# A change to a kernel

A Trainium2 kernel in Tile. Each change is traced through the code before it is run; then its result is given, and at the end why.

## The inputs

From the reference program:

~~~python
D_MODEL = 1024
BATCH = 1
SEQ = 1024
DEPTH = 2
CTX_LEN = 256
GRID_W = 64
HEAD_DIM = 64
DN_HEADS = 4
GA_HEADS = 4
GA_KV_HEADS = 2
WA_HEADS = 4
WA_KV_HEADS = 2
FT_GROUPS = 4
FT_GROUP_DIM = 64
D_MIX = (DN_HEADS + GA_HEADS + WA_HEADS) * HEAD_DIM + FT_GROUPS * FT_GROUP_DIM
DN_DIM = DN_HEADS * HEAD_DIM
DN_COLS = 4 * DN_DIM + 4 * DN_HEADS
GA_COLS = (GA_HEADS + 2 * GA_KV_HEADS) * HEAD_DIM
WA_COLS = (WA_HEADS + 2 * WA_KV_HEADS) * HEAD_DIM
FT_COLS = FT_GROUPS * FT_GROUP_DIM
IN_COLS = DN_COLS + GA_COLS + WA_COLS + FT_COLS
CONV_W = 3
DN_CHUNK = 64
Q_BLOCK = 128
WINDOW = 128
ROPE_THETA = 10000.0
FFN_HIDDEN = 256 * math.ceil(8 * D_MODEL / (3 * 256))
N_MOD = 6
EPS = 1e-6
NEG_INF = -1e30
kernel_name = 'hybrid_dit_deltanet_gqa_window_fourier'
_drawn_inputs = setup_inputs
def setup_inputs(seed: int = 0) -> dict:
    key = jax.random.key(seed)
    ks = jax.random.split(key, 22)
    f32 = jnp.float32
    def normal(k, shape, scale):
        return jax.random.normal(k, shape, f32) * scale
    def gain(k, shape):
        return 1.0 + 0.02 * jax.random.normal(k, shape, f32)
    dt = jnp.exp(jax.random.uniform(ks[11], (DEPTH, 2, DN_HEADS), f32, math.log(1e-3), math.log(1e-1)))
    return {
        'x': normal(ks[0], (BATCH, SEQ, D_MODEL), 1.0),
        'c': normal(ks[1], (BATCH, D_MODEL), 1.0),
        'ctx': normal(ks[2], (BATCH, CTX_LEN, D_MODEL), 1.0),
        'c_ctx': normal(ks[3], (D_MODEL,), 1.0),
        'norm1_g': gain(ks[4], (DEPTH, D_MODEL)),
        'norm2_g': gain(ks[5], (DEPTH, D_MODEL)),
        'w_ada': normal(ks[6], (DEPTH, D_MODEL, N_MOD * D_MODEL), 0.5 * D_MODEL ** -0.5),
        'b_ada': normal(ks[7], (DEPTH, N_MOD * D_MODEL), 0.01),
        'w_in': normal(ks[8], (DEPTH, D_MODEL, IN_COLS), D_MODEL ** -0.5),
        'dn_conv_w': normal(ks[9], (DEPTH, CONV_W, 3 * DN_DIM), CONV_W ** -0.5),
        'dn_A_log': jnp.log(jax.random.uniform(ks[10], (DEPTH, 2, DN_HEADS), f32, 1.0, 16.0)),
        'dn_dt_bias': dt + jnp.log(-jnp.expm1(-dt)),
        'dn_norm_g': gain(ks[12], (DEPTH, HEAD_DIM)),
        'ga_q_norm': gain(ks[13], (DEPTH, HEAD_DIM)),
        'ga_k_norm': gain(ks[14], (DEPTH, HEAD_DIM)),
        'wa_q_norm': gain(ks[15], (DEPTH, HEAD_DIM)),
        'wa_k_norm': gain(ks[16], (DEPTH, HEAD_DIM)),
        'wa_sink': normal(ks[17], (DEPTH, WA_HEADS), 0.5),
        'w_out': normal(ks[18], (DEPTH, D_MIX, D_MODEL), D_MIX ** -0.5),
        'w_ffn_gate': normal(ks[19], (DEPTH, D_MODEL, FFN_HIDDEN), D_MODEL ** -0.5),
        'w_ffn_up': normal(ks[20], (DEPTH, D_MODEL, FFN_HIDDEN), D_MODEL ** -0.5),
        'w_ffn_down': normal(ks[21], (DEPTH, FFN_HIDDEN, D_MODEL), FFN_HIDDEN ** -0.5),
    }
def setup_inputs(seed=0):
    import zlib
    import numpy as np
    out = dict(_drawn_inputs(seed))
    spreads = {}
    factors = {'ctx': 3.663,
     'norm1_g': 8.0,
     'norm2_g': 6.386,
     'b_ada': 3.875,
     'dn_norm_g': 8.0,
     'ga_q_norm': 8.0,
     'ga_k_norm': 8.0,
     'wa_q_norm': 8.0,
     'wa_k_norm': 8.0,
     'wa_sink': 8.0}
    for name, (base, spread) in spreads.items():
        noise = np.random.default_rng([zlib.crc32(name.encode()), seed]).standard_normal(out[name].shape)
        drawn = base * np.exp(spread * noise) if base else spread * noise
        out[name] = jnp.asarray(drawn.astype(out[name].dtype))
    for name, factor in factors.items():
        out[name] = (out[name] * factor).astype(out[name].dtype)
    return out
~~~

## The kernel

This version passes the check below. Parts that the changes do not touch are left out, as marked.

~~~python
# ... lines 1 to 5 stand in the diff
from concourse import mybir
F32 = mybir.dt.float32
F32R = mybir.dt.float32r
BF16 = mybir.dt.bfloat16
AF = mybir.ActivationFunctionType
ALU = mybir.AluOpType
AX = mybir.AxisListType
# ... lines 13 to 17 left out
L = 2
# ... lines 19 to 21 left out
NB = (512, 512, 256)
CT = 2
# ... lines 24 to 27 left out
CFG = dict(u4=21, z4=4, o4=2, y4=3, u8=2, w=8, s2=6, k1=4)
class Kern:
    def __init__(self, ctx, tc, ins, out, dbg=None):
        self.tc, self.nc, self.ins, self.out = tc, tc.nc, ins, out
        self.dbg = dbg or {}
        nc = tc.nc
        self.V, self.A, self.G, self.T, self.S = nc.vector, nc.scalar, nc.gpsimd, nc.tensor, nc.sync
        self.pool = ctx.enter_context(tc.tile_pool(name="sb", bufs=1))
        self.pp = ctx.enter_context(tc.tile_pool(name="ps", bufs=1, space=PSUM))
        self.dp = ctx.enter_context(tc.tile_pool(name="dr", bufs=1, space=DRAM))
        self.n = 0
        self.bufs = dict(CFG)
# ... lines 40 to 48 left out
    def u8(self, dt=F32, name="u8"):
        return self.t("u8", [128, 2048], dt)
    def s2(self, dt=F32):
        return self.t("s2", [128, 512], dt)
    def u4(self, dt=F32):
        return self.t("u4", [128, 1024], dt)
    def z4(self, dt=F32):
        return self.t("z4", [128, 1024], dt)
    def k1(self, dt=F32):
        return self.t("k1", [128, 256], dt)
    def w(self, dt=F32):
        return self.t("w", [128, 1088], dt)
# ... lines 61 to 63 left out
    def ps(self):
        return self.pp.tile([128, 512], F32, name=self.nm("b1"), tag="b1", bufs=5)
    def d1(self):
        return self.pp.tile([128, 512], F32, name=self.nm("d1"), tag="d1", bufs=1)
    def d2(self):
        return self.pp.tile([128, 2, 512], F32, name=self.nm("d2"), tag="d2", bufs=1)
# ... lines 70 to 86 left out
    def after(self, i, o):
        self.tc.add_manual_dep(i.ins, o.ins.name, mybir.DependencyInfo(
            mybir.DependencyClass.NoSync, mybir.DependencyReason.DATA), reason="table set")
    def tt(self, out, a, b, op, eng=None):
        return (eng or self.V).tensor_tensor(out=out, in0=a, in1=b, op=op)
    def stt(self, out, a, s, b, o0, o1):
        return self.V.scalar_tensor_tensor(out=out, in0=a, scalar=s, in1=b, op0=o0, op1=o1)
    def mm(self, out, l, r, start=True, stop=True):
        return self.T.matmul(out, l, r, start=start, stop=stop)
    def split(self, src, hi, lo, lo_eng=None):
        self.A.copy(hi, src)
        self.tt(lo, src, hi.bitcast(F32), ALU.subtract, lo_eng)
    def wload(self, src, n, lo_eng=None):
        raw, hi, lo = self.w(), self.w(F32R), self.w(F32R)
        self.S.dma_start(out=raw[:, :n], in_=src)
        self.split(raw[:, :n], hi[:, :n], lo[:, :n], lo_eng or self.G)
        return hi, lo
    def consts(self):
        i = self.ins
        self.cst = self.one([128, NCST])
        self.S.dma_start(out=self.cst, in_=i["cst"])
        self.bcst = self.one([128, NBCST], BF16)
        self.S.dma_start(out=self.bcst, in_=i["bcst"])
# ... lines 110 to 112 left out
        self.blk = c[:, CBK:CBK + 128]
# ... lines 114 to 129 left out
        for l in range(L):
            p = self.one([128, NPAR])
            self.S.dma_start(out=p, in_=i["par"][l])
            self.par.append(p)
        cc = self.one([128, 16])
        self.S.dma_start(out=cc, in_=i["cc"])
        self.cs = self.one([128, 8, 32])
        self.V.memset(self.cs, 0.0)
        self.act(self.cs[:, :, 0:2], cc.rearrange("p (k r) -> p k r", r=2), AF.Silu)
        self.eps, self.ln8 = self.one([128, 1]), self.one([128, 1])
        self.V.memset(self.eps, EPS)
        self.V.memset(self.ln8, -math.log(8.0))
        self.nea = []
        for l in range(L):
            n = self.one([128, 8])
            self.act(n, self.par[l][:, PAL:PAL + 8], AF.Exp)
            self.V.tensor_scalar(out=n, in0=n, scalar1=-1.0, scalar2=None, op0=ALU.mult)
            self.nea.append(n)
        self.sk8 = []
        for l in range(L):
            n = self.one([128, 4])
            self.V.tensor_scalar(out=n, in0=self.par[l][:, PSK:PSK + 4], scalar1=8.0, scalar2=None, op0=ALU.mult)
# ... lines 152 to 168 stand in the diff
        mod = self.mod[l]
        ba = self.par[l][:, PBA + md * 8:PBA + md * 8 + 8].rearrange("p (g j) -> p g j", g=4)
        for r in range(2):
            self.tt(mod[:, r, md, :].rearrange("p (g j) -> p g j", g=4), pv[:, :, :, r], ba, ALU.add)
        if md in (1, 4):
            w = 0 if md == 1 else 1
# ... lines 175 to 180 stand in the diff
            t = self.u8(dt).rearrange("p (k n) -> p k n", n=n)
            return [t[:, k, :] for k in range(8)], [t]
        per = 1024 // n
        ts = [self.t((tags or {}).get(j, "u4"), [128, 1024], dt).rearrange("p (k n) -> p k n", n=n) for j in range(8 // per)]
        return [ts[k // per][:, k % per, :] for k in range(8)], ts
    def xload(self, blk, src):
        x, ts = self.act_tiles(blk, tags=({0: "z4", 1: "z4", 2: "o4", 3: "o4"}, {}, {0: "z4", 1: "z4"})[blk])
        for j, t in enumerate(ts):
# ... lines 189 to 205 stand in the diff
                self.act(ss, x[k], AF.Square)
            else:
# ... lines 208 to 213 stand in the diff
        self.act(rs, ps, AF.Ln, scale=1.0 / D, bias=self.eps)
        self.act(rs, rs, AF.Exp, scale=-0.5)
        for k in range(8):
            t = self.s2()[:, :n]
# ... lines 218 to 224 stand in the diff
        ks = list(ks)
        for j, k in enumerate(ks):
            a, b = first and j == 0, last and j == len(ks) - 1
            self.mm(ps, wh(k), xh(k), a, False)
# ... lines 229 to 232 left out
    def ffn_hidden(self, l, i, blks, h):
        g_ = self.wk(self.wload(self.ins["wg"][l, i], 1024))
        u_ = self.wk(self.wload(self.ins["wu"][l, i], 1024))
        out = {}
        hd = self.u8(F32R)
        for b in blks:
            n = NB[b]
            x = (lambda k, b=b: h[b][0][k], lambda k, b=b: h[b][1][k])
            if b == CT:
                p = self.ps()
                pg, pu = p[:, :n], p[:, n:]
                hc = self.s2(F32R)
# ... lines 245 to 250 left out
            sg = self.s2()[:, :n]
            self.act(sg, pg, AF.Silu)
            self.tt(sg, sg, pu, ALU.mult)
            self.split(sg, *out[b], self.V)
        return out
    def ffn_down(self, l, i, blks, hid, x, last):
        d_ = self.wk(self.wload(self.ins["wd"][l, i], 1024))
        gate = self.mod[l][:, :, 5, :]
        c = 0
        for b in blks:
            for m in range(8):
                if c % 4 == 0:
                    two = self.d2()
                pd = (two[:, 0, :], two[:, 1, :], self.d1() if c % 4 == 2 else None,
                      self.ps() if c % 4 == 3 else None)[c % 4][:, :NB[b]]
                c += 1
                self.mm(pd, d_[0](m), hid[b][0], True, False)
                self.mm(pd, d_[0](m), hid[b][1], False, False)
                self.mm(pd, d_[1](m), hid[b][0], False, True)
                self.stt(x[b][m], pd, gate[:, int(b == CT), m:m + 1], x[b][m], ALU.mult, ALU.add)
                if last is not None:
# ... lines 272 to 284 stand in the diff
        for b in blks:
            ps = self.ps()[:, :NB[b]]
            self.fm(ps, w, (lambda k: h[b][0][k], lambda k: h[b][1][k]))
            evict(b, ps)
    def proj_tm(self, l, g, blks, h, evict, ab=(), bg=None):
        cols = 272 if g == 0 else 256
        src = self.ins["wt0"][l] if g == 0 else self.ins["wt"][l, g - 1]
        ws = [self.wload(src[kh], 4 * cols) for kh in range(2)]
        ws = [[t[:, :4 * cols].rearrange("p (k c) -> p k c", c=cols) for t in w] for w in ws]
        for b in blks:
            n = 16 if b in ab else cols
            for j in range(NB[b] // 128):
                ps = self.ps()[:, :n]
                sl = slice(j * 128, (j + 1) * 128)
                for k in range(8):
                    wh, wl = ws[k // 4][0][:, k % 4, :n], ws[k // 4][1][:, k % 4, :n]
                    xh, xl = h[b][0][k][:, sl], h[b][1][k][:, sl]
                    self.mm(ps, xh, wh, k == 0, False)
                    self.mm(ps, xh, wl, False, False)
                    self.mm(ps, xl, wh, False, k == 7)
                evict(b, j, ps)
                if bg:
                    bg()
    def dn_new(self, lat, l, with_o):
        s = Seq()
        s.lat, s.l, s.with_o = lat, l, with_o
        s.T, s.blks = (8, (0, 1)) if lat else (2, (CT,))
        s.ab = self.t("ab", [128, 8, 16])
        if lat:
            kq = {(a, b): self.u4().rearrange("p (j n) -> p j n", j=2) for b in range(2) for a in range(2)}
            vt = {b: self.u4().rearrange("p (a n) -> p a n", a=2) for b in range(2)}
            s.kqb = lambda a, b: kq[a, b]
            s.vtb = lambda a, b: vt[b][:, a, :]
        else:
            kq = self.u4().rearrange("p (a j n) -> p a j n", a=2, j=2)
            vv = self.u4()
            vt = vv[:, :512].rearrange("p (a n) -> p a n", a=2)
            s.o4 = [vv[:, 512:].rearrange("p (t c) -> p t c", c=256)]
            S = self.u4().rearrange("p (d s i) -> p d s i", d=2, i=64)
# ... lines 324 to 326 left out
        s.kq = lambda a, t: s.kqb(a, t // 4 if lat else CT)[:, :, (t % 4) * 128:(t % 4 + 1) * 128]
# ... lines 328 to 334 left out
        self.act(dst, ps, AF.Copy, scale=w[:, 1:2])
# ... lines 336 to 354 left out
        ps = self.d1()[:, :n]
        self.mm(ps, self.blk, sq)
        self.act(rs, ps, AF.Ln, bias=self.eps)
        self.act(rs, rs, AF.Exp, scale=-0.5, bias=self.ln8 if j == 1 else 0.0)
        self.tt(x, x, rs, ALU.mult)
    def dn_gates(self, s):
        T, par = s.T, self.par[s.l]
        ab = s.ab[:, :T, :]
# ... lines 363 to 367 left out
        self.V.tensor_scalar(out=u[:, :, 8:16], in0=ab[:, :, 8:16], scalar1=-1.0, scalar2=None, op0=ALU.mult)
# ... lines 369 to 373 left out
        G = sm("g_g")
        self.tt(G, u[:, :, 0:8], bc(self.nea[s.l]), ALU.mult)
        ps = self.d1()
# ... lines 377 to 379 left out
        s.G, s.BC, s.KD = G, sm("g_bc"), sm("g_kd")
# ... lines 381 to 390 left out
        pt = self.d1()[:, :T * 8].rearrange("p (t c) -> p t c", c=8)
# ... lines 392 to 403 left out
    def dn_gram(self, s, t):
# ... lines 405 to 410 left out
        ps = self.d1()
# ... lines 412 to 418 left out
        for c in range(2):
            cs = slice(64 * c, 64 * c + 64)
            for a in range(2):
                for e in range(2):
                    er = slice(64 * e, 64 * e + 64)
                    kq = s.kq(a, t)
# ... lines 425 to 443 left out
        self.S.dma_start(out=s.dr[t][:, :, 0:n], in_=ki[:, :, 0:n])
        self.S.dma_start(out=s.dr[t][:, :, 512:], in_=v.unsqueeze(1).broadcast_to([128, 2, 256]))
    def dn_solve(self, s):
        ns = 4 * s.T
        V = self.V
        zs = []
        xt = self.z4().rearrange("p (s i) -> p s i", i=32)
        for d in range(2):
            z = self.z4().rearrange("p (a b) -> p a b", a=32)
            for q in range(4):
                r = slice(32 * q, 32 * q + 32)
                cb = slice(32 * (q % 2), 32 * (q % 2) + 32)
                src = s.S[d][r, :ns, cb]
                if ns < 32:
                    src = src.unsqueeze(1).broadcast_to([32, 32 // ns, ns, 32]).rearrange("p r s i -> p i r s")
                else:
                    src = src.rearrange("p s i -> p i s")
# ... lines 461 to 488 left out
        vt = self.z4().rearrange("p (s i) -> p s i", i=32)
        for s0 in range(0, ns, 16):
# ... lines 491 to 508 left out
            for c in range(2):
                for d in range(2):
                    o = slice(64 * c + 32 * d, 64 * c + 32 * d + 32)
                    cb = slice(32 - 32 * d, 64 - 32 * d)
                    self.A.copy(s.S[d][o, s0:s0 + n, cb], px[o])
    def dn_scan(self, s):
        T, nj = s.T, 2 if s.with_o else 1
        if s.lat:
            s.o4 = [self.t("o4", [128, 1024]).rearrange("p (t c) -> p t c", c=256) for _ in range(2)]
        slot = lambda j: s.o4[j // 4][:, j % 4, :]
        half = [slice(0, 64), slice(64, 128)]
        for i in range(2 * T):
            ch = (i, 2 * T - 1 - i)
            Z = self.z4()
            kd, it, v, w = (Z[:, 256 * k:256 * k + 256] for k in range(4))
            for d in range(2):
                R = half[ch[d] % 2]
                src = s.dr[ch[d] // 2][R, d, :]
                if s.with_o:
                    self.S.dma_start(out=Z[R, :768], in_=src)
                else:
                    self.S.dma_start(out=kd[R], in_=src[:, :256])
                    self.S.dma_start(out=v[R], in_=src[:, 512:])
# ... lines 532 to 546 stand in the diff
            for h in range(4):
                hs = slice(64 * h, 64 * h + 64)
                for d in range(2):
                    R = half[ch[d] % 2]
                    self.mm(pv[R, hs], s.S[d][R, 4 * (ch[d] // 2) + h, :], v[R, hs])
            vh = self.k1()
            self.act(vh, pv[:, :256], AF.Copy, scale=-1.0)
            pn = self.d2()
            for a in range(2):
                for d in range(2):
                    R, cs = half[ch[d] % 2], slice(128 * a, 128 * a + 128)
                    self.mm(pn[:, d, cs], kd[R, cs], vh[R, cs])
            if cur is not None:
                sg = self.k1().rearrange("p (d a v) -> p d a v", d=2, a=2)
                for e in range(2):
                    r = half[e]
                    self.tt(sg[r], cur[r, :, :, r], s.GE[r, i].unsqueeze(3).broadcast_to([64, 2, 2, 64]), ALU.mult, self.G)
            for e in range(2):
                r = half[e]
                p4 = pn[r, :, 0:256].rearrange("p d (a c) -> p d a c", a=2)[:, :, :, r]
                if cur is None:
                    self.V.tensor_copy(new[r, :, :, r], p4)
# ... lines 569 to 571 left out
            if s.with_o:
                for h in range(4):
                    hs = slice(64 * h, 64 * h + 64)
                    for d in range(2):
                        R = half[ch[d] % 2]
# ... lines 577 to 588 left out
    def dn_out(self, s, zd, y):
        par, T, n = self.par[s.l], s.T, min(4, s.T)
        for G, o4 in enumerate(s.o4):
            sq = self.z4()[:, :256 * n]
            of = o4.rearrange("p t c -> p (t c)")
            self.tt(sq, of, of, ALU.mult, self.G)
            ms = self.t("ms", [128, 16])[:, :4 * n]
            h64 = lambda ap: ap.rearrange("p (h i) -> p h i", i=64)
            self.V.tensor_reduce(out=ms, in_=h64(sq), axis=AX.X, op=ALU.add)
            self.act(ms, ms, AF.Ln, scale=1.0 / 64, bias=self.eps)
            self.act(ms, ms, AF.Exp, scale=-0.5)
            self.tt(h64(of), h64(of), ms.unsqueeze(2).broadcast_to([128, 4 * n, 64]), ALU.mult, self.G)
            p = self.d2()
            for a in range(2):
                for j in range(n):
                    self.T.transpose(p[:, a, 128 * j:128 * j + 128], o4[:, j, 128 * a:128 * a + 128], self.ident)
            for a in range(2):
                q = p[:, a, :128 * n].rearrange("p (u q i) -> p u q i", q=4, i=64)
                for k in range(2):
                    b = s.blks[k] if s.lat else CT
                    c = y(0, a, b).rearrange("p (c i) -> p c i", i=64)
                    c = (c[:, ::-1] if k else c)[:, n * G:n * G + n]
                    for v in range(2):
                        src = q[:, :, (0, 3)[v] if k == 0 else 1 + v, :]
                        self.act(c[:, v::2], src, AF.Copy, scale=par[:, PDG:PDG + 1])
            yield
        for b in s.blks:
            for a in range(2):
                z = self.z4()[:, :NB[b]]
                self.S.dma_start(out=z, in_=zd[a, b])
                yy = y(0, a, b)
                self.tt(yy, yy, z, ALU.mult, self.G)
        yield
    def rsqrt_small(self, ms, scale):
        sh = list(ms.shape)
        v, y = self.t("rv", [128, 8])[:, :sh[1]], self.t("ry", [128, 8])[:, :sh[1]]
        self.V.tensor_scalar(out=v, in0=ms, scalar1=scale, scalar2=EPS, op0=ALU.mult, op1=ALU.add)
# ... lines 626 to 629 left out
        self.V.tensor_scalar(out=v, in0=v, scalar1=-0.5, scalar2=1.5, op0=ALU.mult, op1=ALU.add)
        self.tt(ms, y, v, ALU.mult)
    def qk_norm(self, l, ps, nh, gi, t, xn, sw, out):
# ... lines 633 to 636 left out
        self.V.tensor_reduce(out=ms, in_=h3(sw), axis=AX.X, op=ALU.add)
# ... lines 638 to 648 left out
        for k in range(2):
            self.tt(s4[:, :, k], x4[:, :, 1 - k], sin, ALU.mult)
        h2 = lambda ap: ap.rearrange("p (h f) -> p h f", f=32)
        self.tt(h2(xn), h2(xn), cos, ALU.mult)
        o4 = out.rearrange("p (h s f) -> p h s f", s=2, f=32)
        for k in range(2):
            self.tt(o4[:, :, k], x4[:, :, k], s4[:, :, k], ALU.add if k else ALU.subtract)
    def q_evict(self, l, g):
        def f(b, j, ps):
            if g == 0:
                self.A.copy(self.ab[b][:, j, :], ps[:, 0:16])
                if ps.shape[1] == 16:
                    return
                ps = ps[:, 16:272]
            x, o = self.s2(), self.s2()
            self.qk_norm(l, ps, 4, 2 * g, None if b == CT else 4 * b + j, x[:, :256], x[:, 256:], o[:, :256])
            self.S.dma_start(out=self.qd[l, g, b][:, j, :], in_=o[:, :256])
        return f
    def kv_evict(self, l, g):
        def f(b, j, ps):
            x, o = self.s2(), self.s2()
            self.A.copy(o[:, 128:256], ps[:, 128:256])
            self.qk_norm(l, ps[:, 0:128], 2, 2 * g + 1, None if b == CT else 4 * b + j, x[:, :128], x[:, 128:256],
# ... lines 672 to 679 stand in the diff
            vr = self.s2()[:, :nt * 128].rearrange("p (t c) -> p t c", t=nt)
            for u in range(2):
                self.S.dma_start(out=kr[:, :, :, u, :], in_=self.kvd[l, g, b][:, :, 0:128].rearrange(
                    "p t (h i) -> p t h i", h=2))
            self.S.dma_start(out=vr, in_=self.kvd[l, g, b][:, :, 128:256])
            if b == CT:
# ... lines 686 to 692 stand in the diff
            for j in range(0, nt, 2):
                ps = self.ps().rearrange("p (h n) -> p h n", h=2)
                for jj in range(2):
                    for h in range(2):
                        self.T.transpose(ps[:, h, jj * 128:(jj + 1) * 128], kr[:, j + jj, h].rearrange("p u i -> p (u i)"),
                                         self.ident)
                sl = slice(j * 128, (j + 2) * 128)
                self.A.copy(k1[0:64, :, sl], ps[0:64])
# ... lines 701 to 715 stand in the diff
            self.S.dma_start(out=qr[:, :, u, :], in_=self.qd[l, g, b][:, j, :].rearrange("p (h i) -> p h i", h=4))
        ps = self.ps()
        for h in range(4):
            self.T.transpose(ps[:, h * 128:(h + 1) * 128], qr[:, h].rearrange("p u i -> p (u i)"), self.ident)
        qt = self.u4(F32R)
        q1, q2 = qt[:, :512], qt[:, 512:]
        self.A.copy(q1, ps)
        self.tt(q2[64:128], ps[64:128], q1[64:128].bitcast(F32), ALU.subtract)
        t = None if b == CT else 4 * b + j
        if t is None:
# ... lines 726 to 730 left out
        for i in loc:
            if room == 0 or (g == 0 and i % 4 == 0):
                runs.append([])
                room = 512
            last = runs[-1][-1] if runs[-1] else None
            if last and last[0] != "c" and (g == 0 or (i // 4 == last[0] // 4 and t not in (i, i - 1))):
                runs[-1][-1] = (last[0], last[1], last[2] + 128)
# ... lines 738 to 742 left out
        for h in range(4):
            kv, q = h // 2, q1[:, h * 128:(h + 1) * 128]
            for n, run in enumerate(runs):
                ps = self.ps()
                for i, o, w in run:
                    k1 = K[CT if i == "c" else i // 4][0][:, kv]
                    msk = g == 1 and i not in ("c", t)
                    c = 0 if i == "c" else i % 4 * 128
                    self.mm(ps[:, o:o + w], q, k1[:, c:c + w], True, not msk)
# ... lines 752 to 755 left out
                self.V.tensor_reduce(out=mx[:, h, n:n + 1], in_=ps[:, :end], axis=AX.X, op=ALU.max)
                yield
        m1 = self.t("m1", [128, 4])
        if len(runs) > 1:
            self.V.tensor_reduce(out=m1, in_=mx[:, :, :len(runs)], axis=AX.X, op=ALU.max)
        else:
            self.V.tensor_copy(m1, mx[:, :, 0])
# ... lines 763 to 766 left out
        self.V.tensor_scalar(out=nm[:, 0:4], in0=m1, scalar1=-1.0, scalar2=None, op0=ALU.mult)
        ps = self.ps()[0:64, :128]
        self.mm(ps, nm, self.identr)
        self.tt(q2[0:64].rearrange("p (h n) -> p h n", h=4), ps.unsqueeze(1).broadcast_to([64, 4, 128]),
                self.ident[0:64, 0:4].unsqueeze(2).broadcast_to([64, 4, 128]), ALU.mult)
        out.extend((q1, q2, loc, t))
        yield
# ... lines 774 to 783 stand in the diff
                for a, (kb, kt) in enumerate(kk):
                    o, ks = ps[:, 256 * a:256 * a + 256], slice(128 * kt, 128 * kt + 128)
                    msk = g == 1 and kb != CT and 4 * kb + kt != t
                    self.mm(o, K[kb][0][:, kv, ks], q1[:, qs], True, False)
                    self.mm(o, K[kb][1][:, kv, ks], q2[:, qs], False, not msk)
                    if msk:
                        m = 256 if 4 * kb + kt < t else 0
                        self.mm(o.rearrange("p (h n) -> p h n", h=2), self.identb,
                                self.mwa[:, m:m + 128].unsqueeze(1).broadcast_to([128, 2, 128]), False, True)
# ... lines 793 to 799 stand in the diff
                    f, e = i + a == 0, i + a == len(keys) - 1
                    self.mm(py, v[:, 0:128], hi[:, cs], f, False)
# ... lines 802 to 807 stand in the diff
                self.mm(ps, self.sel, q2[:, qs])
                for e in range(2):
                    self.act(r[64:128, 256 + 128 * e:384 + 128 * e], ps[64:128, 128 * e:128 * e + 128], AF.Exp, scale=0.125,
                             bias=self.par[l][64:128, PSK + 2 * kv + e:PSK + 2 * kv + e + 1])
                self.tt(r[64:128, :256], py[64:128], r[64:128, 256:], ALU.add)
                self.V.reciprocal(r[0:64, :256], r[64:128, :256])
            else:
                self.V.reciprocal(r[0:64, :256], py[64:128])
            o = slice(j * 128, j * 128 + 128)
            for e in range(2):
                self.tt(y(1 + g, kv, b)[64 * e:64 * e + 64, o], py[0:64, 128 * e:128 * e + 128],
                        r[0:64, 128 * e:128 * e + 128], ALU.mult)
            yield
    def u_evict(self, l):
        def f(b, j, ps):
            u = self.s2()[:, :256]
            self.A.copy(u, ps)
            self.S.dma_start(out=self.ud[l, b][:, j, :], in_=u)
        return f
    def u_load(self, l, b):
        n = NB[b] // 128
        raw, hi, lo = (x[:, :256 * n].rearrange("p (t c) -> p t c", c=256)
                       for x in (self.u4(), self.u4(F32R), self.u4(F32R)))
        self.S.dma_start(out=raw, in_=self.ud[l, b])
        self.split(raw, hi, lo, self.G)
        return hi, lo
    def chan(self, ps, z, uh, ul, first, last):
        th, tl = self.chn[0][:, z, :], self.chn[1][:, z, :]
# ... lines 836 to 838 left out
    def fourier(self, l, y):
# ... lines 840 to 842 left out
        for z in range(2):
            pz = [self.ps() for _ in range(2)]
            for k2 in range(4):
                hi, lo = (t[:, :1024].rearrange("p (t n) -> p t n", t=2) for t in
# ... lines 847 to 873 left out
    def fourier_ctx(self, y):
        hi, lo = (t[:, :512].rearrange("p (t n) -> p t n", t=2) for t in self.wload(self.ins["tabc"], 512))
        uc = self.u_load(0, CT)
        for c in range(2):
            u = lambda z, t: uc[z][:, t, c * 128:(c + 1) * 128]
            pz = self.ps()[:, :256]
            for t in range(2):
                self.mm(pz, u(0, t), hi[:, t, :], t == 0, False)
                self.mm(pz, u(0, t), lo[:, t, :], False, False)
                self.mm(pz, u(1, t), hi[:, t, :], False, t == 1)
            m2 = self.s2()[:, :256]
            self.act(m2, pz, AF.Copy, scale=2.0)
            m = self.s2(F32R)
            self.split(m2, m[:, :256], m[:, 256:], self.V)
# ... lines 888 to 891 left out
            self.chan(p[:, 128:130], 0, m[:, 128:130], m[:, 384:386], True, True)
            ps_, a = self.s2(), y(3, c, CT)
            self.A.copy(ps_[:, :130], p)
            self.tt(a[:, 1:128], ps_[:, 1:128], q[:, 1:128], ALU.subtract)
# ... lines 896 to 908 stand in the diff
            def f(b, ps):
                z = self.s2()[:, :NB[b]]
                self.act(z, ps, AF.Silu)
                self.S.dma_start(out=zd[m - 6, b], in_=z)
            return f
        for b in range(3):
            self.ud[l, b] = self.dram([128, NB[b] // 128, 256])
            for g in range(2):
                self.qd[l, g, b] = self.dram([128, NB[b] // 128, 256])
                self.kvd[l, g, b] = self.dram([128, NB[b] // 128, 256])
        yt = {}
        def y(g, kt, b):
            if b == CT:
                if (g // 2, CT) not in yt:
                    yt[g // 2, CT] = self.t("u4" if g > 1 else "y4", [128, 1024]).rearrange("p (g k n) -> p g k n", g=2, k=2)
                return yt[g // 2, CT][:, g % 2, kt, :]
            if (g, b) not in yt:
# ... lines 926 to 946 stand in the diff
        self.chn = [ct[:, u] for u in range(2)]
        self.split(ch.rearrange("p (z c) -> p z c", z=2), self.chn[0], self.chn[1], self.V)
        if wc:
# ... lines 950 to 981 stand in the diff
                if b != CT or g in (2, 0):
                    f = yt[g // 2 if b == CT else g, b]
                    if g in (1, 3) or b == CT:
# ... lines 985 to 1026 stand in the diff
            self.dn_gram(s, t)
            yield
# ... lines 1029 to 1046 stand in the diff
    import ml_dtypes
    p = np.arange(128)
    same = (p[:, None] // 64) == (p[None, :] // 64)
    cst = np.zeros((128, NCST), np.float32)
# ... lines 1051 to 1087 left out
def _layout(i):
# ... lines 1089 to 1097 left out
    def tm(w):
        c = w.shape[-1]
        return w.reshape(L, 2, 4, 128, c).transpose(0, 1, 3, 2, 4).reshape(L, 2, 128, 4 * c)
    o["wdn"] = fm(np.concatenate([w[:, :, 512:768], w[:, :, 0:256], w[:, :, 256:512], w[:, :, 768:1024]], -1), 8)
    o["wt0"] = tm(w[:, :, 1024:1296])
    o["wt"] = np.stack([tm(w[:, :, a:a + 256]) for a in (1296, 1552, 1808, 2064)], 1)
    o["wout"] = fm(i["w_out"], 8)
    o["wg"], o["wu"] = fm(i["w_ffn_gate"], NHID), fm(i["w_ffn_up"], NHID)
    o["wd"] = i["w_ffn_down"].reshape(L, NHID, 128, 1024)
    col = lambda a: a.reshape(L, -1, 128).transpose(0, 2, 1)
    row = lambda a: np.broadcast_to(a.reshape(L, 1, -1), (L, 128, a.size // L))
    cv = i["dn_conv_w"]
    cv = np.concatenate([cv[:, :, 512:768], cv[:, :, 0:256], cv[:, :, 256:512]], -1)
    cv = cv.reshape(L, 3, 6, 128).transpose(0, 3, 2, 1).reshape(L, 128, 18)
    dg = np.concatenate([i["dn_norm_g"]] * 2, -1).reshape(L, 128, 1)
# ... lines 1113 to 1115 left out
    o.update(_consts())
    return {k: np.ascontiguousarray(v) for k, v in o.items()}
def kernel(**inputs):
    import concourse.bacc as bacc
    from concourse.bass_utils import run_bass_kernel_spmd
    a = _layout(inputs)
# ... lines 1122 to 1128 stand in the diff
    y = np.asarray(r.results[0]["yT"]).reshape(2, 4, 128, 2, 512).transpose(0, 4, 1, 3, 2)
    return np.ascontiguousarray(y).reshape(1, SEQ, D)
~~~

## The check

Each version is built for the chip and then run in the instruction-level simulator with its race detector on. The run must end, and the outputs must be finite and agree with the reference within bounds. A version can fail by a data race, a semaphore race, a deadlock, NaN or inf, wrong values, a read of memory that it has not written, or a refusal by the build. The simulator fills memory that was never written with NaN and refuses most reads of bytes that still belong to an earlier tile. Tile gives a tile its slot at its first write; tiles of one tag take their slots in the order in which the code first writes them, while other ready work may be reordered; a deadlock over slots is found when the kernel is built.

## Change 1, to the kernel above

~~~diff
--- before.py
+++ after.py
@@ -1,5 +1,6 @@
 import math
 from contextlib import ExitStack
+from itertools import chain
 import numpy as np
 import concourse.bass as bass
 import concourse.tile as tile
@@ -152,17 +153,18 @@
             self.sk8.append(n)
         self.mod = [self.one([128, 2, 6, 8]) for _ in range(L)]
         self.am = [self.one([128, 2, 2, 8]) for _ in range(L)]
-    def ada(self, l, md, raw_=None):
-        ps = self.ps()
+    def ada(self, l, md, beside=False):
+        ps = self.d1() if beside else self.ps()
         src = self.ins["wada"][l]
         for k in range(8):
-            raw = (raw_ or self.w)()
+            raw = self.w()
             self.S.dma_start(out=raw[:, :1024], in_=src[k * 128:(k + 1) * 128, md * 1024:(md + 1) * 1024])
             for g in range(4):
                 self.mm(ps[32 * g:32 * g + 32, :256], self.cs[:, k, :], raw[:, g * 256:(g + 1) * 256], k == 0, k == 7)
-        m4 = self.s2()
+            yield
+        m4 = self.k1() if beside else self.s2()
         self.A.copy(m4[:, :256], ps[:, :256])
-        pt = self.ps()
+        pt = self.d1() if beside else self.ps()
         for j in range(2):
             self.T.transpose(pt[:, j * 128:(j + 1) * 128], m4[:, j * 128:(j + 1) * 128], self.ident)
         pv = pt[:, :256].rearrange("p (j g c) -> p g j c", j=2, g=4, c=32)
@@ -175,6 +177,7 @@
             pn = self.par[l][:, (PN1, PN2)[w]:(PN1, PN2)[w] + 8]
             for r in range(2):
                 self.stt(self.am[l][:, r, w, :], mod[:, r, md, :], 1.0, pn, ALU.add, ALU.mult)
+        yield
     def act_tiles(self, blk, dt=F32, tags=None):
         n = NB[blk]
         if tags == "u8":
@@ -189,17 +192,8 @@
             s = src["ctxT"][j] if blk == CT else src["xT"][blk, j]
             self.S.dma_start(out=t, in_=s.rearrange("p (k n) -> p k n", n=NB[blk]))
         return x
-    def norm(self, x, blk, l, which):
+    def norm(self, x, blk, l, which, h):
         n, r = NB[blk], int(blk == CT)
-        sh = self.mod[l][:, r, 3 * which, :]
-        am = self.am[l][:, r, which, :]
-        th = tl = None
-        if which == 0 and blk == CT:
-            th = tl = "u8"
-        elif blk == 1:
-            th, tl = {0: "y4", 1: "y4", 2: "y4"}, ({0: "o4", 1: "o4"} if which == 0 else None)
-        hi, _ = self.act_tiles(blk, F32R, th)
-        lo, _ = self.act_tiles(blk, F32R, tl)
         ss = self.s2()[:, :n]
         for k in range(8):
             if k == 0:
@@ -208,6 +202,15 @@
                 sq = self.s2()[:, :n]
                 self.act(sq, x[k], AF.Square)
                 self.tt(ss, ss, sq, ALU.add)
+            yield
+        sh = self.mod[l][:, r, 3 * which, :]
+        am = self.am[l][:, r, which, :]
+        th = tl = None
+        if which == 0 and blk == CT:
+            th = tl = "u8"
+        elif blk == 1:
+            th, tl = {0: "y4", 1: "y4", 2: "y4"}, ({0: "o4", 1: "o4"} if which == 0 else None)
+        h[blk] = hi, lo = self.act_tiles(blk, F32R, th)[0], self.act_tiles(blk, F32R, tl)[0]
         ps = self.ps()[:, :n]
         self.mm(ps, self.ones, ss)
         rs = self.s2()[:, :n]
@@ -218,7 +221,7 @@
             self.stt(t, x[k], am[:, k:k + 1], rs, ALU.mult, ALU.mult)
             self.act(hi[k], t, AF.Identity, bias=sh[:, k:k + 1])
             self.stt(lo[k], t, sh[:, k:k + 1], hi[k].bitcast(F32), ALU.add, ALU.subtract)
-        return hi, lo
+            yield
     def fm(self, ps, w, x, ks=range(8), first=True, last=True):
         wh, wl = w
         xh, xl = x
@@ -272,13 +275,17 @@
                     last(b, m)
     def ffn(self, l, x, blks, h, last=None):
         prev = None
+        side = chain(*(self.ada(l + 1, md) for md in range(6))) if l + 1 < L else iter(())
         for i in range(NHID):
             cur = self.ffn_hidden(l, i, blks, h)
-            if l + 1 < L and i % 3 == 1 and i // 3 < 6:
-                self.ada(l + 1, i // 3)
+            if 0 < i < 19:
+                for _ in range(3):
+                    next(side, None)
             if prev is not None:
                 self.ffn_down(l, i - 1, blks, prev, x, None)
             prev = cur
+        for _ in side:
+            pass
         self.ffn_down(l, NHID - 1, blks, prev, x, last)
     def proj_fm(self, l, m, blks, h, evict):
         w = self.wk(self.wload(self.ins["wdn"][l, m], 1024))
@@ -532,15 +539,15 @@
             cur, new = self.cur
             h4 = lambda ap: ap.rearrange("p (h v) -> p h v", h=4)
             if cur is not None:
-                g = self.d2()[:, 0, :]
+                g = self.d2()
                 for j in range(nj):
                     for a in range(2):
                         for d in range(2):
-                            R, o = half[ch[d] % 2], 256 * j + 128 * a
-                            self.mm(g[R, o:o + 128], s.kq(a, ch[d] // 2)[:, j, R], cur[:, d, a, :])
+                            R, o = half[ch[d] % 2], 128 * a
+                            self.mm(g[R, j, o:o + 128], s.kq(a, ch[d] // 2)[:, j, R], cur[:, d, a, :])
                 eg = s.EG[:, i, :].unsqueeze(2).broadcast_to([128, 4, 64])
                 for j in range(nj):
-                    self.tt(h4(w), h4(g[:, 256 * j:256 * j + 256]), eg, ALU.mult)
+                    self.tt(h4(w), h4(g[:, j, :256]), eg, ALU.mult)
                     if j == 0:
                         self.tt(v, v, w, ALU.subtract)
             pv = self.d1()
@@ -672,8 +679,7 @@
                          o[:, 0:128])
             self.S.dma_start(out=self.kvd[l, g, b][:, j, :], in_=o[:, :256])
         return f
-    def kv_load(self, l, g):
-        K = {}
+    def kv_load(self, l, g, K):
         for b in (CT, 0, 1):
             nt = NB[b] // 128
             kr = self.u4()[:, :nt * 256].rearrange("p (t h u i) -> p t h u i", t=nt, h=2, u=2)
@@ -686,7 +692,7 @@
                 kk = self.u4(F32R)
                 k1, k2 = kk[:, :512], kk[:, 512:1024]
             else:
-                k1, k2 = self.w(F32R)[:, :1024], self.w(F32R)[:, :1024]
+                k1, k2 = ((self.z4 if g else self.w)(F32R)[:, :1024] for _ in range(2))
             self.G.memset(k2[0:64].bitcast(F32), 0.0)
             self.G.memset(k2[0:4].bitcast(F32), 1.0)
             k1, k2 = (k.rearrange("p (h n) -> p h n", h=2) for k in (k1, k2))
@@ -701,15 +707,22 @@
                 self.A.copy(k2[64:128, :, sl], ps[64:128])
                 self.tt(k1[64:128, :, sl], ps[64:128], k2[64:128, :, sl].bitcast(F32), ALU.subtract)
             v = {}
+            yield
             for j in range(0, nt, 2):
-                vt = (self.u4 if b == CT else self.w)(F32R)[:, :768].rearrange("p (t h c) -> p t h c", t=2, h=2)
+                if b == CT:
+                    vt = self.u4(F32R)
+                elif g == 0:
+                    vt = self.w(F32R)
+                else:
+                    vt = self.u8(F32R) if j == 0 else vt[:, 1024:]
+                v2 = vt[:, :768].rearrange("p (t h c) -> p t h c", t=2, h=2)
                 src = vr[:, j:j + 2].rearrange("p t (h i) -> p t h i", h=2)
-                self.A.copy(vt[:, :, :, 0:64], src)
-                self.G.memset(vt[:, :, :, 64:128].bitcast(F32), 1.0)
-                self.tt(vt[:, :, :, 128:192], src, vt[:, :, :, 0:64].bitcast(F32), ALU.subtract, self.G)
-                v[j], v[j + 1] = vt[:, 0], vt[:, 1]
+                self.A.copy(v2[:, :, :, 0:64], src)
+                self.G.memset(v2[:, :, :, 64:128].bitcast(F32), 1.0)
+                self.tt(v2[:, :, :, 128:192], src, v2[:, :, :, 0:64].bitcast(F32), ALU.subtract, self.G)
+                v[j], v[j + 1] = v2[:, 0], v2[:, 1]
             K[b] = k1, k2, v
-        return K
+            yield
     def scores(self, l, g, b, j, K, out):
         qr = self.s2().rearrange("p (h u i) -> p h u i", h=4, u=2)
         for u in range(2):
@@ -774,10 +787,11 @@
     def attend(self, l, g, b, j, K, sc, y):
         q1, q2, loc, t = sc
         keys = [(CT, 0), (CT, 1)] + [(i // 4, i % 4) for i in loc]
-        for kv in range(2):
-            qs = slice(256 * kv, 256 * kv + 256)
-            py = self.ps()[:, :256]
-            for i in range(0, len(keys), 2):
+        PY = [self.ps()[:, :256] for _ in range(2)]
+        for i in range(0, len(keys), 2):
+            for kv in range(2):
+                qs = slice(256 * kv, 256 * kv + 256)
+                py = PY[kv]
                 kk = keys[i:i + 2]
                 w = 256 * len(kk)
                 ps = self.ps()
@@ -793,7 +807,7 @@
                 P, hl = self.s2(), self.u4(F32R)
                 self.act(P[:, :w], ps[:, :w], AF.Exp, scale=0.125)
                 hi, lo = hl[:, :w], hl[:, 512:512 + w]
-                self.split(P[:, :w], hi, lo, self.V if i % 4 == 0 else self.G)
+                self.split(P[:, :w], hi, lo, self.V if (i // 2 + kv) % 2 == 0 else self.G)
                 for a, (kb, kt) in enumerate(kk):
                     v = K[kb][2][kt][:, kv]
                     cs = slice(256 * a, 256 * a + 256)
@@ -802,6 +816,9 @@
                     self.mm(py[0:64], v[:, 128:192], hi[:, cs], False, False)
                     self.mm(py, v[:, 0:128], lo[:, cs], False, e)
                 yield
+        for kv in range(2):
+            qs = slice(256 * kv, 256 * kv + 256)
+            py = PY[kv]
             r = self.s2()
             if g == 1:
                 ps = self.ps()[:, :256]
@@ -896,13 +913,9 @@
             self.V.tensor_copy(a[:, 0:1], ps_[:, 0:1])
             self.tt(a[:, 129:256][:, ::-1], ps_[:, 1:128], q[:, 1:128], ALU.add)
             self.V.tensor_copy(a[:, 128:129], ps_[:, 128:129])
-    def layer(self, l, x):
+    def layer(self, l, H):
         i = self.ins
         wc = l == 0
-        H = {}
-        H[CT] = self.norm(x[CT], CT, l, 0)
-        for b in (0, 1):
-            H[b] = self.norm(x[b], b, l, 0)
         self.cur = (None, self.st[0])
         zd = {(a, b): self.dram([128, NB[b]]) for a in range(2) for b in range(3)}
         def z_evict(m):
@@ -926,21 +939,33 @@
                 yt[g, b] = self.t("u4" if g else "y4", [128, 1024]).rearrange("p (k n) -> p k n", k=2)
             return yt[g, b][:, kt, :]
         sc = self.dn_new(False, l, wc)
+        qev, kev, uev = [self.q_evict(l, g) for g in range(2)], [self.kv_evict(l, g) for g in range(2)], self.u_evict(l)
+        tm = ((0, qev[0]), (1, kev[0]), (2, qev[1]), (3, kev[1]), (4, uev))
         for m in range(8):
             if wc or m not in (2, 3, 6, 7):
                 self.proj_fm(l, m, (CT,), H, z_evict(m) if m > 5 else lambda b, ps: self.dn_conv(sc, m, b, ps))
+        self.ab = {CT: sc.ab}
+        gc = chain(self.dn_prep(sc), self.dn_solve(sc), self.dn_scan(sc))
+        for g, ev in tm:
+            if wc or g in (0, 1, 3):
+                self.proj_tm(l, g, (CT,), H, ev, () if wc else (0,), bg=lambda: next(gc, None) if g else None)
+        for _ in range(4):
+            next(gc, None)
         sl = self.dn_new(True, l, True)
         for m in range(8):
             self.proj_fm(l, m, (0, 1), H, z_evict(m) if m > 5 else lambda b, ps: self.dn_conv(sl, m, b, ps))
-        self.ab = {CT: sc.ab, 0: sl.ab[:, 0:4], 1: sl.ab[:, 4:8]}
-        self.proj_tm(l, 0, (CT,), H, self.q_evict(l, 0), () if wc else (CT,))
-        g1 = self.dn_first(sc)
-        self.proj_tm(l, 0, (0, 1), H, self.q_evict(l, 0), bg=lambda: next(g1, None))
-        g2 = self.dn_rest(sc, sl, g1, zd, y, wc)
-        step = lambda: next(g2, None)
-        kev = [self.kv_evict(l, g) for g in range(2)]
-        for g, ev in ((1, kev[0]), (2, self.q_evict(l, 1)), (3, kev[1]), (4, self.u_evict(l))):
-            self.proj_tm(l, g, (CT, 0, 1) if wc or g in (1, 3) else (0, 1), H, ev, bg=step)
+            next(gc, None)
+        for _ in gc:
+            pass
+        self.ab.update({0: sl.ab[:, 0:4], 1: sl.ab[:, 4:8]})
+        l2 = self.dn_l2s(sl)
+        self.proj_tm(l, 0, (0, 1), H, qev[0], bg=lambda: next(l2, None))
+        K = [{}, {}]
+        dn = chain(l2, self.dn_prep(sl, False), self.dn_solve(sl), self.dn_scan(sl), self.dn_out(sc, zd, y) if wc else (),
+                   self.dn_out(sl, zd, y))
+        step = lambda: next(dn, None)
+        for g, ev in tm[1:]:
+            self.proj_tm(l, g, (0, 1), H, ev, bg=step)
         ch = self.s2()[:, :256]
         self.S.dma_start(out=ch, in_=i["chan"])
         ct = self.s2(F32R).rearrange("p (u z c) -> p u z c", u=2, z=2)
@@ -950,32 +975,41 @@
             self.fourier_ctx(y)
         for _ in self.fourier(l, y):
             step()
-        for g in range(2):
-            K = self.kv_load(l, g)
-            prev = None
-            for q in [(b, j) for b in ((CT, 0, 1) if wc else (0, 1)) for j in range(NB[b] // 128)] + [None]:
-                out = []
-                gens = [self.scores(l, g, *q, K, out)] if q else []
-                if prev:
-                    gens.append(self.attend(l, g, *prev[0], K, prev[1], y))
-                n = 0
-                while gens:
-                    gens = [x for x in gens if next(x, self) is not self]
-                    n += 1
-                    if n % 4 == 0:
-                        step()
-                prev = (q, out)
-            if wc and g == 0:
-                for _ in g2:
+        for _ in self.kv_load(l, 0, K[0]):
+            step()
+        tiles = [(g, b, j) for g in range(2) for b in ((CT, 0, 1) if wc else (0, 1)) for j in range(NB[b] // 128)]
+        nt = len(tiles) // 2
+        queue, side = [], iter(())
+        for n in range(len(tiles) + 2):
+            if n == nt - 1:
+                for _ in dn:
                     pass
-                for md in range(2, 6):
-                    self.ada(0, md, self.z4)
-        for _ in g2:
+                for _ in self.kv_load(l, 1, K[1]):
+                    pass
+                if wc:
+                    side = chain(*(self.ada(0, md, True) for md in range(2, 6)))
+            gens = []
+            if n < len(tiles):
+                g, b, j = tiles[n]
+                queue.append([])
+                gens.append(self.scores(l, g, b, j, K[g], queue[-1]))
+            if n > 1:
+                g, b, j = tiles[n - 2]
+                gens.append(self.attend(l, g, b, j, K[g], queue[n - 2], y))
+            c = 0
+            while gens:
+                gens = [x for x in gens if next(x, self) is not self]
+                c += 1
+                if c % 3 == 0:
+                    step()
+                    next(side, None)
+        for _ in side:
             pass
         blks = (CT, 0, 1) if wc else (0, 1)
         xn = {b: self.xload(b, self.xsrc[l]) for b in blks}
         gate = self.mod[l][:, :, 2, :]
         h2 = {}
+        before = iter(())
         for b in blks:
             yh, yl = {}, {}
             for g in (1, 2, 3, 0):
@@ -985,42 +1019,50 @@
                         low = self.u8(F32R)
                     hi, lo = (t.rearrange(*(("p (g k n) -> p g k n",) if b == CT else ("p (k n) -> p k n",)), k=2, n=NB[b])
                               for t in (self.u4(F32R), low[:, 1024:] if g in (2, 0) else low[:, :1024]))
-                    self.split(f, hi, lo, self.G)
+                    self.split(f, hi, lo, self.V if g in (1, 2) else self.G)
                     for e in ((g // 2 * 2, g // 2 * 2 + 1) if b == CT else (g,)):
                         for k in range(2):
                             yh[2 * e + k], yl[2 * e + k] = ((t[:, e % 2, k] if b == CT else t[:, k]) for t in (hi, lo))
+            norm = self.norm(xn[b], b, l, 1, h2)
             for m in range(8):
                 w = self.wk(self.wload(i["wout"][l, m], 1024))
                 ps = self.ps()[:, :NB[b]]
                 self.fm(ps, w, (lambda k: yh[k], lambda k: yl[k]), ks=(2, 3, 4, 5, 6, 7, 0, 1))
                 self.stt(xn[b][m], ps, gate[:, int(b == CT), m:m + 1], xn[b][m], ALU.mult, ALU.add)
-            h2[b] = self.norm(xn[b], b, l, 1)
-        last = None
-        if l == L - 1:
-            def last(b, m):
+                next(norm)
+                next(before, None)
+                next(before, None)
+            before = norm
+        for _ in before:
+            pass
+        nxt = {}
+        norms = {b: self.norm(xn[b], b, l + 1, 0, nxt) for b in blks} if l + 1 < L else {}
+        def last(b, m):
+            if l == L - 1:
                 self.S.dma_start(out=self.out[b, m // 2, :, (m % 2) * 512:(m % 2 + 1) * 512], in_=xn[b][m])
+                return
+            next(norms[b])
+            if b != CT:
+                self.S.dma_start(out=self.xsrc[1]["xT"][b, m // 2].rearrange("p (k n) -> p k n", k=2)[:, m % 2], in_=xn[b][m])
+            p = norms[{CT: None, 0: CT, 1: 0}[b]] if b != CT else iter(())
+            next(p, None)
+            next(p, None)
         self.ffn(l, xn, blks, h2, last)
-        return xn
-    def dn_first(self, s):
-        yield from self.dn_prep(s)
-        yield from self.dn_solve(s)
-    def dn_rest(self, sc, sl, g1, zd, y, wc):
-        yield from g1
-        yield from self.dn_prep(sl)
-        yield from self.dn_scan(sc)
-        if wc:
-            yield from self.dn_out(sc, zd, y)
-        yield from self.dn_solve(sl)
-        yield from self.dn_scan(sl)
-        yield from self.dn_out(sl, zd, y)
-    def dn_prep(self, s):
-        if s.lat:
-            s.S = [self.u8().rearrange("p (s i) -> p s i", i=64) for _ in range(2)]
+        for p in norms.values():
+            for _ in p:
+                pass
+        return nxt
+    def dn_l2s(self, s):
         for b in s.blks:
             for a in range(2):
                 for j in range(2 if s.with_o else 1):
                     self.dn_l2(s, a, j, b)
                     yield
+    def dn_prep(self, s, l2=True):
+        if l2:
+            yield from self.dn_l2s(s)
+        if s.lat:
+            s.S = [self.u8().rearrange("p (s i) -> p s i", i=64) for _ in range(2)]
         self.dn_gates(s)
         yield
         for t in range(s.T):
@@ -1029,18 +1071,19 @@
     def run(self):
         self.consts()
         self.qd, self.kvd, self.ud = {}, {}, {}
-        x = {b: self.xload(b, self.ins) for b in (CT, 0, 1)}
-        for md in (0, 1):
-            self.ada(0, md)
+        x = {CT: self.xload(CT, self.ins)}
+        for md in (1, 0):
+            for _ in self.ada(0, md):
+                pass
+        x.update({b: self.xload(b, self.ins) for b in (0, 1)})
         xs = {"xT": self.dp.tile([2, 4, 128, 1024], F32, name="xs", tag="xs")}
         self.xsrc = [self.ins, xs]
+        H = {}
+        for b in (CT, 0, 1):
+            for _ in self.norm(x[b], b, 0, 0, H):
+                pass
         for l in range(L):
-            if l:
-                for b in (0, 1):
-                    for j in range(4):
-                        self.S.dma_start(out=xs["xT"][b, j].rearrange("p (k n) -> p k n", k=2)[:, 0], in_=x[b][2 * j])
-                        self.S.dma_start(out=xs["xT"][b, j].rearrange("p (k n) -> p k n", k=2)[:, 1], in_=x[b][2 * j + 1])
-            x = self.layer(l, x)
+            H = self.layer(l, H)
 class Seq:
     pass
 def _consts():
@@ -1122,7 +1165,7 @@
     nc = bacc.Bacc("TRN2", target_bir_lowering=False, num_devices=1)
     aps = {k: nc.dram_tensor(k, v.shape, mybir.dt.from_np(v.dtype), kind="ExternalInput").ap() for k, v in a.items()}
     out = nc.dram_tensor("yT", (2, 4, 128, 1024), F32, kind="ExternalOutput").ap()
-    with tile.TileContext(nc) as tc:
+    with tile.TileContext(nc, schedule_with_timeline_sim=True) as tc:
         with ExitStack() as ctx:
             Kern(ctx, tc, aps, out).run()
     r = run_bass_kernel_spmd(nc, [a], core_ids=[0])
~~~

### Trace

1. Hunks in order.
 - `chain` is imported.
 - `ada` becomes a generator with 9 yields; `beside` moves PSUM to `d1` and `m4` to `k1`.
 - `norm` becomes a generator: 8 yields of squares, then `act_tiles`, one `ps()`, `rs`, and 8 yields of `t`/hi/lo.
 - `ffn` spreads `ada(l+1)` over the loop.
 - `dn_scan` puts `g` on both banks of `d2`.
 - `kv_load` becomes a generator; for g=1 it uses `z4` and `u8`.
 - `attend` holds two `py` tiles and interleaves kv.
 - `layer` runs the context projections first, then the latents, then one pipeline over both attention groups.
 - The out-projection overlaps norm 2; `last` runs the next layer's norm 1 inside the final `ffn_down`.
 - `run` primes `H`; TileContext gains an option.

2. `ada`. Each md yields once for each of 8 k and once at the end, 9 in all; six md give 54. `0 < i < 19` is 18 trips of 3 calls, also 54, so `side` is empty before the last pair. In `run`, md 1 is drained before md 0, and `am` reads only md 1 and `PN1`. The norm reads `am` and `sh` after both. Closed.

3. `dn_scan` `g`. Row j writes `g[R, j, o:o+128]` with o 0 or 128, and the reader takes `g[:, j, :256]`. Both `R` halves over d cover 128 partitions, since `ch` is (i, 2T-1-i), of opposite parity. The reads match the writes.

4. Context projection in layer 1. Here `ab` is `(0,)` while `blks` is `(CT,)` with CT=2, so n is 272 instead of 16. `q_evict` then also normalises and stores into `qd[1, 0, CT]`, which `layer` has created. The attention list for wc false leaves CT out, so the store is surplus. `self.ab[CT]` still gets columns 0:16. For g=0 the lambda does not advance `gc`, so the gates do not read `ab` too early. Harmless.

5. `kv_load` g=1. The two latent blocks need 4 `z4` tiles for k1/k2 and 2 `u8` tiles for v; both tags have exactly that many. `vt[:, 1024:]` at j=2 stays inside the 2048 columns. Does the delta chain still hold `z4` or `u8`? `for _ in dn: pass` precedes the load, so its last readers come earlier in the code. `ada(0, md, True)` uses `w`, `d1` and `k1`, none of them held by K[1]. Closed.

6. `attend` holds 2 of the 5 `b1` banks, and `scores` and the key loop take one transient bank each. The first key step writes `py` with start f for each kv, in separate tiles. Closed.

7. Next, `last` in layer 0. `norms` has CT, 0 and 1 with which=0. For CT, `th = tl = "u8"`, so hi and lo are two `u8` tiles; `u8` has 2 slots. What else holds `u8` then? `ffn_hidden` takes `hd = self.u8(F32R)` per trip. NHID is 2816/128 = 22. `ffn_down(20)` has finished with the older hd, but hd(21) is read by `ffn_down(21)` itself. The lines assigning `out[b]` for b 0 and 1 are left out; hd's 2048 columns are hi and lo of 512 for two blocks, and CT has its own `hc`. So one `u8` is free: hi_CT takes it, and lo_CT cannot be placed until the last matmul of block 1 has read hd(21).

8. Does that delay close into a cycle? The s2 tag (6 slots) is run in code order. CT m=0..7: ss_CT and seven short sq. Block 0, m=0: `next(norms[0])` writes ss_0, then two steps of norm CT write rs_CT, t0, t1. m=1: sq, t2, t3. m=2: the next sq.
 - ss_CT is freed by the matmul with `self.ones`, and hc by the CT down matmuls.
 - t0..t3 are each read by `self.stt(lo[k], t, ...)`, which has no slot to write, so all four stay live.
 - rs_CT is read by later t's, and ss_0 is unfinished.
 Live: ss_0, rs_CT, t0, t1, t2, t3, which is 6 of 6. The sq of block 0, m=2 has no slot, so ss_0 cannot be completed.

9. Do the matmuls of block 1 need anything from that? They use `d_`, hd, and PSUM; their `stt` does not touch s2. In `ffn_down`, c runs 0..7 for CT, 8..15 for block 0, 16..23 for block 1. Tiles with c % 4 == 3 come from `self.ps()`, tag `b1`: c=19 and c=23 in block 1. But `last(1, 0)`, after c=16, does `p = norms[0]` and `next(p)`: this is its ninth call, so it takes `ps = self.ps()` and writes it with `self.mm(ps, self.ones, ss)`. That `b1` tile precedes c=19 in the code, and tiles of one tag are first written in code order.

10. The ring: the c=19 matmuls wait for norm 0's `ps` to be first written; that waits for ss_0; ss_0 waits for an s2 slot; the s2 slots wait for the lo_CT writes; lo_CT waits for hd(21); hd(21) waits for the c=19 and c=23 matmuls. Does a free bank help? No: the five `b1` banks may be free, the tag order alone holds c=19. Does reordering ready work help? Every lo[k] of CT lies in the same slotless tile, and s2 order puts the sq behind t3. Nothing breaks the ring.

11. Could hi_CT and lo_CT both be placed earlier? `act_tiles` runs in the ninth `next` of norm CT, in block 0, and needs ss_CT finished after `stt(x[CT][7])` of `ffn_down(21)`. hd(21) is written in `ffn_hidden(21)`, before it in tag order. So hd(21) always comes first.

12. The same pattern in the out-projection overlap: norm 2 of CT takes u4 tiles, with no `u8` hi/lo, so that ring does not arise there. Layer 1's `last` only issues DMAs.

13. Weighing. The surplus q work in step 4 changes nothing that is read. The slot ring of steps 7 to 10 is independent of schedule and would be met while the kernel is built, before any value exists. The one inferred link is that hd carries the block 1 hidden values, in omitted lines. The forecast is a deadlock over slots in layer 0's last `ffn_down`.

Verdict before the run: it deadlocks (chance of passing: 9 in 100).

### Result

The version deadlocked.

~~~text
DeadlockException: Deadlock detected!
Tile w_3072_18089 (needed by I-18092, InstTensorTensor from kernel.py::92) is waiting for a slot of tag 'w' of pool 'sb' (bufs=8); all of that tag's slots are held by w_2943_17655, w_2944_17656, w_3063_18017, w_3064_18018, w_3067_18053, w_3068_18054, w_3070_18087, w_3071_18088.
Tile u8_2962_17730 (needed by I-17740, InstTensorScalarPtr from kernel.py::94) is waiting for a slot of tag 'u8' of pool 'sb' (bufs=2); all of that tag's slots are held by u8_2911_17368, u8_2961_17729.
Tile s2_2971_17766 (needed by I-17767, InstActivation from kernel.py::78) is waiting for a slot of tag 's2' of pool 'sb' (bufs=6); all of that tag's slots are held by s2_2960_17726, s2_2964_17733, s2_2965_17737, s2_2966_17741, s2_2968_17753, s2_2969_17757.
If the tiles on a line above must be live at the same time, raise bufs= for their tag or give some of them another tag.
  line 1168, in kernel: with tile.TileContext(nc, schedule_with_timeline_sim=True) as tc:
~~~

## Trying a fix

Steps 7 to 10 found it: `u8_2911_17368` fits hd(21), `u8_2961_17729` hi_CT, and `u8_2962_17730` lo_CT, wanted by `stt`; `s2_2971_17766` is the blocked square. The `w` line follows from it. Only lo_CT must leave `u8`, since hi_CT has a slot.

~~~diff
--- before.py
+++ after.py
@@ -208,5 +208,5 @@
         th = tl = None
         if which == 0 and blk == CT:
-            th = tl = "u8"
+            th = "u8"
         elif blk == 1:
             th, tl = {0: "y4", 1: "y4", 2: "y4"}, ({0: "o4", 1: "o4"} if which == 0 else None)
~~~

With `tl` None, lo_CT takes two `u4` tiles, freed by the last `ffn_hidden`. In the last `ffn_down`, `u4` then holds 4 of x, 2 of CT, 8 of block 0 and 3 of block 1: 17 of 21. The context phase counts about 16, and H[CT] is finished before the latent chain takes six more. Left-out `u4` users and layer 1, which the deadlock hid from the check, remain the risk; values do not change. Chance of passing: 83 in 100.

The patched version passed the check.

The run confirms that taking lo_CT out of `u8` lets the build order every instruction, layer 1 included; the patched version was not run on a chip. The patch cures the fault and keeps norm 1 inside the last `ffn_down`. Its price is two `u4` slots, from norm 1 through the context projections, in layer 0's opening norm too. The count of 17 is safe as an upper bound, but the try places the last three too early: norm 1 of block 1 has taken only its eight square steps when `ffn_down` ends, so its three `u4` tiles come in the drain `for p in norms.values()`. Inside the last `ffn_down` the same count gives 14. The run does not test these slot counts.

## Why change 1 failed

The deciding rule is the stated one: Tile gives a slot at the first write, and tiles of one tag are first written in code order. A ring through several tags therefore stays closed even where one of them, here `b1`, may have free slots. The message names no `b1` wait; that link is derived from the code.

Before the change the same `u8` choice was safe, because norm 1 ran after the FFN, when `hd` was dead.

On a chip. The build stops while the instructions are being ordered, so no program exists and nothing reaches a chip.

The trace in hindsight. Steps 7 to 10 decided it, and the message and the passing run bear them out. Recounting the names in code order gives exactly the six `s2` holders of step 8. The 54 calls of step 2 and the NHID of 22 in step 7 also recount correctly.

Step 7 rested on left-out lines for `hd` carrying block 1's hidden values; the `u8` slot still held agrees with it. The `b1` link of step 9 remains a derivation. The trace named no second fault, and the patched version, which keeps the lines of steps 3 to 6, showed none.

To carry over. When a norm or similar stage is moved inside a loop whose operands are still live, count the slots of every tag it takes together with those operands. Then follow the code order of first writes in the shared tags to see whether the work that would free a slot stands behind the work that needs it.
